# A change to a kernel

A Trainium2 kernel in Tile. Each change is traced through the code before it is run; then its result is given, and at the end why.

## The inputs

From the reference program:

~~~python
D_MODEL = 1024
BATCH = 1
SEQ = 1024
DEPTH = 2
CHUNK = 64
Q_BLOCK = 128
NORM_EPS = 1e-6
SB_HEADS = 8
SB_HEAD_DIM = 64
SB_WIDTH = SB_HEADS * SB_HEAD_DIM
POOL_WINDOWS = (2, 4, 8, 16)
POOL_GROUPS = len(POOL_WINDOWS)
POOL_WIDTH = D_MODEL - SB_WIDTH
POOL_GROUP_DIM = POOL_WIDTH // POOL_GROUPS
EVEN_IN_WIDTH = 3 * SB_WIDTH + POOL_WIDTH
EVEN_MIX_WIDTH = SB_WIDTH + POOL_WIDTH
GLA_HEADS = 4
GLA_KEY_WIDTH = D_MODEL // 2
GLA_VALUE_WIDTH = D_MODEL
GLA_KEY_DIM = GLA_KEY_WIDTH // GLA_HEADS
GLA_VALUE_DIM = GLA_VALUE_WIDTH // GLA_HEADS
GLA_GATE_RANK = 16
GLA_TAU = 16.0
ODD_IN_WIDTH = 2 * GLA_KEY_WIDTH + 2 * GLA_VALUE_WIDTH + GLA_GATE_RANK
FFN_HIDDEN = 2816
CONV_WIDTH = 3
N_EVEN = (DEPTH + 1) // 2
N_ODD = DEPTH // 2
kernel_name = "hybrid_stickbreak_pool_gla_convffn"
_drawn_inputs = setup_inputs
def setup_inputs(seed: int = 0) -> dict:
    key = jax.random.key(seed)
    ks = jax.random.split(key, 20)
    f32 = jnp.float32
    def nrm(k, shape, scale):
        return jax.random.normal(k, shape, f32) * scale
    return {
        "x": nrm(ks[0], (BATCH, SEQ, D_MODEL), 1.0),
        "mix_norm_even": 1.0 + nrm(ks[1], (N_EVEN, D_MODEL), 0.02),
        "w_in_even": nrm(ks[2], (N_EVEN, D_MODEL, EVEN_IN_WIDTH), D_MODEL ** -0.5),
        "sb_q_gain": 1.0 + nrm(ks[3], (N_EVEN, SB_HEAD_DIM), 0.02),
        "sb_k_gain": 1.0 + nrm(ks[4], (N_EVEN, SB_HEAD_DIM), 0.02),
        "pool_w": nrm(ks[5], (N_EVEN, POOL_GROUPS, POOL_GROUP_DIM, POOL_GROUP_DIM), POOL_GROUP_DIM ** -0.5),
        "pool_scale": 1.0 + nrm(ks[6], (N_EVEN, POOL_WIDTH), 0.1),
        "w_out_even": nrm(ks[7], (N_EVEN, EVEN_MIX_WIDTH, D_MODEL), EVEN_MIX_WIDTH ** -0.5),
        "mix_norm_odd": 1.0 + nrm(ks[8], (N_ODD, D_MODEL), 0.02),
        "w_in_odd": nrm(ks[9], (N_ODD, D_MODEL, ODD_IN_WIDTH), D_MODEL ** -0.5),
        "gla_w_a2": nrm(ks[10], (N_ODD, GLA_GATE_RANK, GLA_KEY_WIDTH), GLA_GATE_RANK ** -0.5),
        "gla_b_a": nrm(ks[11], (N_ODD, GLA_KEY_WIDTH), 0.01),
        "gla_o_gain": 1.0 + nrm(ks[12], (N_ODD, GLA_VALUE_DIM), 0.02),
        "w_out_odd": nrm(ks[13], (N_ODD, GLA_VALUE_WIDTH, D_MODEL), GLA_VALUE_WIDTH ** -0.5),
        "ffn_norm": 1.0 + nrm(ks[14], (DEPTH, D_MODEL), 0.02),
        "ffn_w_up": nrm(ks[15], (DEPTH, D_MODEL, 2 * FFN_HIDDEN), D_MODEL ** -0.5),
        "ffn_conv_w": nrm(ks[16], (DEPTH, CONV_WIDTH, 2 * FFN_HIDDEN), CONV_WIDTH ** -0.5),
        "ffn_conv_b": nrm(ks[17], (DEPTH, 2 * FFN_HIDDEN), 0.01),
        "ffn_w_down": nrm(ks[18], (DEPTH, FFN_HIDDEN, D_MODEL), FFN_HIDDEN ** -0.5),
    }
def setup_inputs(seed=0):
    import zlib
    import numpy as np
    out = dict(_drawn_inputs(seed))
    spreads = {}
    factors = {'mix_norm_even': 2.816,
     'sb_q_gain': 8.0,
     'sb_k_gain': 8.0,
     'mix_norm_odd': 3.473,
     'gla_b_a': 22.145,
     'gla_o_gain': 21.871,
     'ffn_norm': 2.878,
     'ffn_conv_b': 6.012}
    for name, (base, spread) in spreads.items():
        noise = np.random.default_rng([zlib.crc32(name.encode()), seed]).standard_normal(out[name].shape)
        drawn = base * np.exp(spread * noise) if base else spread * noise
        out[name] = __import__('jax').numpy.asarray(drawn.astype(out[name].dtype))
    for name, factor in factors.items():
        out[name] = (out[name] * factor).astype(out[name].dtype)
    return out
~~~

## The kernel

This version passes the check below. Parts that the changes do not touch are left out, as marked.

~~~python
import itertools
from contextlib import ExitStack
from types import SimpleNamespace
import numpy as np
import concourse.bass as bass
import concourse.tile as tile
from concourse import mybir
from concourse.masks import make_identity
from concourse._compat import with_exitstack
F32 = mybir.dt.float32
R32 = mybir.dt.float32r
AF = mybir.ActivationFunctionType
ALU = mybir.AluOpType
P = 128
T = 1024
D = 1024
KT = D // P
NT = T // P
EPS = 1e-6
MASK = 1e30
HEADS = 8
HD = 64
NPAIR = HEADS // 2
POOLG = 4
HALO = 16
GH = 4
GDK = 128
GDV = 256
RANK = 16
NCH = T // 64
TAU = 16.0
FH = 2816
FT = FH // P
FGROUP = 2
C_MIXE = 0
C_FFN0 = 8
C_MIXO = 16
C_FFN1 = 24
C_QG = 32
C_KG = 33
C_PS = 34
C_BA = 38
C_OG = 42
C_CONV = 44
NPAR = C_CONV + 2 * 4 * 2 * FT
# ... lines 46 to 68 left out
):
    nc = tc.nc
    V, S, G, PE = nc.vector, nc.scalar, nc.gpsimd, nc.tensor
    PSUM = bass.MemoryType.PSUM
    ctx.enter_context(tc.manual_schedule(engines={mybir.EngineType.PE}))
    const = ctx.enter_context(tc.tile_pool(name="const", bufs=1))
    wpool = ctx.enter_context(tc.tile_pool(name="wpool", bufs=2))
    hpool = ctx.enter_context(tc.tile_pool(name="hpool", bufs=16))
    small = ctx.enter_context(tc.tile_pool(name="small", bufs=2))
    xpool = ctx.enter_context(tc.tile_pool(name="xpool", bufs=11))
    psum = ctx.enter_context(tc.tile_pool(name="psum", bufs=1, space=PSUM))
    dram = ctx.enter_context(tc.tile_pool(name="dram", bufs=1, space=bass.MemoryType.DRAM))
    def slot(dtype, name):
        return xpool.tile([P, T], dtype, tag="x", name=name)
    turns = {}
    def share_out(**uses):
        turns.clear()
        turns.update({u: itertools.cycle(b) for u, b in uses.items()})
    def bank(tag):
        return psum.tile([P, 512], F32, tag=f"bank{next(turns[tag])}", name=tag)
    share_out(lin=(0, 1), z=(2, 3), t=(4, 5), d=(6, 7))
    HALVES = [slice(0, 512), slice(512, 1024)]
    ORDER = [0, 4, 1, 5, 2, 6, 3, 7]
    def load_split(src, pool=None, tags=("whi", "wlo", "wraw"), eng=None, nb=2, raw=None, parts=None,
                   fetched=None):
        srcs = src if isinstance(src, list) else [src]
        n = sum(a.free_size() for a in srcs)
        pool = pool or wpool
        if fetched is not None:
            raw = fetched
        elif raw is None:
            raw = (pool if len(tags) > 2 else wpool).tile([P, n], F32, tag=tags[2] if len(tags) > 2 else "wraw",
                                                      name="wraw", bufs=2 if "draw" in tags else 1)
        hi = pool.tile([P, n], R32, tag=tags[0], name="whi", bufs=nb)
        lo = pool.tile([P, n], R32, tag=tags[1], name="wlo", bufs=nb)
        def fetch(cs):
            if not isinstance(src, list):
                nc.sync.dma_start(raw[:, cs], src[:, cs])
                return
            c = 0
            for a in src:
                to = raw[:, c:c + a.free_size()]
                nc.sync.dma_start(to if len(a.shape) == 2 else to.rearrange("p (m k) -> p m k", k=a.shape[2]), a)
                c += a.free_size()
        def part(cs):
            if fetched is None:
                fetch(cs)
            S.copy(hi[:, cs], raw[:, cs])
            (eng or V).tensor_tensor(lo[:, cs], raw[:, cs], hi[:, cs].bitcast(F32), op=ALU.subtract)
        if parts is not None:
            parts.extend(lambda cs=cs: part(cs) for cs in HALVES)
        else:
            part(slice(0, n))
        return hi, lo
    def mm3(out, w, a, first, last):
        (wh, wl), (ah, al) = w, a
        n = len(out)
        for i in range(n):
            PE.matmul(out[i], wh, ah[i], start=first, stop=False)
        for i in range(n):
            PE.matmul(out[i], wh, al[i], start=False, stop=False)
        for i in range(n):
            PE.matmul(out[i], wl, ah[i], start=False, stop=last)
    def halves(t):
        return [t[:, cs] for cs in HALVES]
    def run(*gens):
        for g in gens:
            for _ in g:
                pass
    class Filler:
        def __init__(self):
            self.gens, self.debt = [], 0.0
        def add(self, *gens):
            self.gens += gens
# ... lines 143 to 176 left out
    def primed(gen, load):
        c = next(gen)
        load()
        yield c
        yield from gen
    def linear(src, h, evac, tag, ks=None, eng=None, late=None):
        w = load_split(src, eng=eng) if not isinstance(src, tuple) else src
        ks = ks or list(range(KT))
        ps = [bank(tag), bank(tag)]
        for n, k in enumerate(ks):
            sl = slice(k * P, (k + 1) * P)
            mm3(ps, (w[0][:, sl], w[1][:, sl]), (halves(h[k][0]), halves(h[k][1])),
                n == 0, n == len(ks) - 1)
            yield 1.3
        if late is not None:
            late.append(lambda: [evac(cs, p) for cs, p in zip(HALVES, ps)])
            return
        for cs, p in zip(HALVES, ps):
            evac(cs, p)
    def linear_h(src, h, evac, ks=None, eng=None, tag="lin"):
        w = load_split(src, eng=eng) if not isinstance(src, tuple) else src
        ks = ks or list(range(KT))
        for cs in HALVES:
            ps = bank(tag)
            for n, k in enumerate(ks):
                sl = slice(n * P, (n + 1) * P)
                mm3([ps], (w[0][:, sl], w[1][:, sl]), ([h[k][0][:, cs]], [h[k][1][:, cs]]),
                    n == 0, n == len(ks) - 1)
                yield 0.65
            evac(cs, ps)
    class Norm:
        def __init__(self, gain_col, acc_tile, sq_tile, add_eng=None):
            self.col, self.acc_tile, self.sq_tile = gain_col, acc_tile, sq_tile
            self.h, self.add_eng = [], add_eng
        def add(self, x, parts=None):
            k = len(self.h)
            hi = hpool.tile([P, T], R32, tag="h", name="h_hi")
            lo = hpool.tile([P, T], R32, tag="h", name="h_lo")
            g = pcol(self.col + k)
            for cs in parts or [slice(0, T)]:
                S.activation(hi[:, cs], x[:, cs], AF.Copy, scale=g)
                V.scalar_tensor_tensor(lo[:, cs], x[:, cs], g, hi[:, cs].bitcast(F32), op0=ALU.mult,
                                       op1=ALU.subtract)
            self.h.append((hi, lo))
            if k == 0:
                self.acc = self.acc_tile()
                S.activation(self.acc, x, AF.Square)
                return
            sq = self.sq_tile()
            S.activation(sq, x, AF.Square)
            (self.add_eng or (V if k == KT - 1 else G)).tensor_tensor(self.acc, self.acc, sq, op=ALU.add)
        def stats(self, tag):
            st = bank(tag)
            for j in range(NT):
                PE.matmul(st[:, 2 * j:2 * j + 2], self.acc[:, j * P:(j + 1) * P], ones[:, 0:2],
                          start=True, stop=True, skip_group_check=True)
            rt = small.tile([P, NT], F32, tag="rt", name="rt")
            S.activation(rt, st[:, 0:2 * NT].rearrange("p (j c) -> p j c", c=2)[:, :, 0],
                         AF.Sqrt, scale=1.0 / D, bias=epsc)
            V.reciprocal(rstd_tok, rt)
            self.dg = self.sq_tile()
            V.tensor_tensor(self.dg.rearrange("p (j m) -> p j m", m=P),
                            ident.unsqueeze(1).to_broadcast([P, NT, P]),
                            rstd_tok.unsqueeze(2).to_broadcast([P, NT, P]), op=ALU.mult)
        def spread(self, tags):
            for cs in HALVES:
                bc = bank(next(tags))
                PE.matmul(bc, ones, self.dg[:, cs], start=True, stop=True)
                S.copy(rstd_bc[:, cs], bc)
    class NormBlocks(Norm):
        def __init__(self, layer, gain_col, acc_tile, sq_tile):
            Norm.__init__(self, gain_col, acc_tile, sq_tile)
            self.layer, self.n = layer, 0
            self.b11, self.b12, self.b21, self.b22 = [], [], [], []
        def block(self, src, g=None):
            t = hpool.tile([P, T], R32, tag="h", name="blk")
            hi, lo = t[:, 0:512], t[:, 512:T]
            S.activation(hi, src, AF.Copy, scale=g)
            V.scalar_tensor_tensor(lo, src, g, hi.bitcast(F32), op0=ALU.mult, op1=ALU.subtract)
            return t
        def add(self, m, x):
            xs[m] = dram.tile([P, T], F32, tag=f"xs{self.layer}_{m}", name="xs")
            nc.sync.dma_start(xs[m], x)
            g = pcol(self.col + m)
            if m < KT // 2:
                self.b11.append(self.block(x[:, 0:512], g))
                self.b12.append(self.block(x[:, 512:T], g))
            else:
                self.b21.append(self.block(x[:, 0:512], g))
                self.b22.append(self.block(x[:, 512:T], g))
            self.n += 1
            sq = self.acc_tile() if self.n == 1 else self.sq_tile()
            S.activation(sq, x, AF.Square)
            if self.n == 1:
                self.part = sq
            elif self.n < KT - 1:
                G.dma_start(self.part, sq, accum_op=ALU.add)
            elif self.n == KT - 1:
                self.acc = sq
            else:
                V.tensor_tensor(self.acc, self.acc, sq, op=ALU.add)
                V.tensor_tensor(self.acc, self.acc, self.part, op=ALU.add)
            if m < KT // 2:
                S.activation(x, x, AF.Copy, scale=g)
    prm = const.tile([P, NPAR], F32, name="prm")
    nc.sync.dma_start(prm[:, 0:C_CONV], par[:, 0:C_CONV])
    cntc = const.tile([P, 4, 16], F32, name="cntc")
    ident = const.tile([P, P], F32, name="ident")
    make_identity(nc, ident)
    ones = const.tile([P, P], F32, name="ones")
    G.memset(ones, 1.0)
    epsc = const.tile([P, 1], F32, name="epsc")
    G.memset(epsc, EPS)
    ind2 = const.tile([P, 2], F32, name="ind2")
# ... lines 291 to 293 left out
    rstd_bc = const.tile([P, T], F32, name="rstd_bc")
    rstd_tok = const.tile([P, NT], F32, name="rstd_tok")
    nbig = const.tile([P, P], R32, name="nbig")
    later = const.tile([P, P], R32, name="later")
    def pcol(c):
        return prm[:, c:c + 1]
    ev = ExitStack()
    ep = ev.enter_context(tc.tile_pool(name="even", bufs=2, reuse_waits="tile"))
    def etile(tag, dtype=F32, n=T, bufs=2):
        return ep.tile([P, n], dtype, tag=tag, name=tag, bufs=bufs)
# ... lines 304 to 307 left out
    S.activation(nbig, ident, AF.Copy, scale=-MASK)
    norm = Norm(C_MIXE, lambda: slot(F32, "nacc"), lambda: etile("kl"), V)
# ... lines 310 to 353 left out
    loaded = {}
    def load(name, src, **kw):
        loaded[name] = load_split(src, **kw)
    def qk_prep(p, start=None, then=None):
        if start is not None:
            qg = slot(F32, "qg")
        else:
            pair = qd, kd = [[dram.tile([P, T], F32, tag=f"{n}{p}_{i}", name=n) for i in range(2)] for n in "qk"]
        sc = small.tile([P, 2, NT, 2], F32, tag="sc", name="sc")
        sqs = {}
        def square(i, cs, ps):
            sqs[i, cs.start] = sq = etile("sq", F32, 512, 2)
            S.activation(sq, ps, AF.Square)
        def stats(i):
            st = bank("t" if start is None else "d")
            for j in range(NT):
                sq = sqs[i, 512 * (j // 4)]
                PE.matmul(st[:, 2 * j:2 * j + 2], sq[:, (j % 4) * P:(j % 4 + 1) * P], ind2,
                          start=True, stop=True, skip_group_check=True)
            rb = rstd_tok.unsqueeze(2).to_broadcast([P, NT, 2])
            V.tensor_tensor(sc[:, i], st[:, 0:16].rearrange("p (j c) -> p j c", c=2), rb, op=ALU.mult)
            V.tensor_tensor(sc[:, i], sc[:, i], rb, op=ALU.mult)
        def q_evac(cs, ps):
            g = pcol(C_QG)
            if start is not None:
                S.activation(qg[:, cs], ps, AF.Copy, scale=g)
                square(0, cs, ps)
                return
            t = etile("hq", R32, T, 1)
            S.activation(t[:, 0:512], ps, AF.Copy, scale=g)
            V.scalar_tensor_tensor(t[:, 512:T], ps, g, t[:, 0:512].bitcast(F32), op0=ALU.mult, op1=ALU.subtract)
            square(0, cs, ps)
            for i in range(2):
                nc.sync.dma_start(qd[i][:, cs], t[:, HALVES[i]].bitcast(F32))
        kg = etile("kg", F32, T, 1)
        def k_evac(cs, ps):
            S.activation(kg[:, cs], ps, AF.Copy, scale=pcol(C_KG))
            square(1, cs, ps)
# ... lines 392 to 412 left out
        S.activation(sf, sf, AF.Sqrt, scale=1.0 / HD, bias=epsc)
        V.reciprocal(sf, sf)
        V.tensor_tensor(sc, sc, rstd_tok.unsqueeze(1).unsqueeze(3).to_broadcast([P, 2, NT, 2]), op=ALU.mult)
        qsc = small.tile([P, 2, NT * 2], F32, tag="qsc", name="qsc", bufs=3)
# ... lines 417 to 428 left out
        for i, cs in enumerate(HALVES):
# ... lines 430 to 457 left out
        for cs in parts:
# ... lines 459 to 496 left out
    def pool_out(g, late=False):
        ob = o_b[g]
        gh, gl = load_split(poolw[g], ep, ("gh", "gl"), nb=1, fetched=praw[g])
        if late:
            ph, pl = (hpool.tile([P, T], R32, tag="h", name=n) for n in ("ph", "pl"))
        else:
            ph, pl = (wpool.tile([P, T], R32, tag=t, name=n) for t, n in (("whi", "ph"), ("wlo", "pl")))
# ... lines 504 to 507 left out
        for cs in HALVES:
# ... lines 509 to 512 left out
        if not late:
            o_d[g] = dram.tile([P, T], F32, tag=f"ob{g}", name="ob")
# ... lines 515 to 517 left out
    first, last = [5, 6, 0, 1, 2, 7], [4, 3]
    def out_w(m):
        return [woe[m][:, P:6 * P], wol[0][:, m * P:(m + 1) * P]]
    def split_h(k):
        if k - NPAIR in o_d:
            return load_split(o_d[k - NPAIR], hpool, ("h", "h"), nb=16, eng=G)
        src = o_a[k] if k < NPAIR else o_b[k - NPAIR]
        mh = hpool.tile([P, T], R32, tag="h", name="mh")
        ml = hpool.tile([P, T], R32, tag="h", name="ml")
        S.copy(mh, src)
        V.tensor_sub(ml, src, mh.bitcast(F32))
        return mh, ml
# ... lines 530 to 563 left out
    def out_tile(m, w, both=False):
        x[m] = slot(F32, "x")
        nc.sync.dma_start(x[m], xT[m * P:(m + 1) * P, :])
        for css in [HALVES] if both else [[cs] for cs in HALVES]:
            pss = [bank("lin") for _ in css]
            for n, k in enumerate((0, 7, 6, 1, 2, 5)):
                sl = slice(first.index(k) * P, (first.index(k) + 1) * P)
                mm3(pss, (w[0][:, sl], w[1][:, sl]), [[t[:, cs] for cs in css] for t in mix[k]], n == 0, n == 5)
                yield 0.65 * len(css)
            for cs, ps in zip(css, pss):
                V.tensor_tensor(x[m][:, cs], x[m][:, cs], ps, op=ALU.add)
# ... lines 575 to 608 left out
        S.activation(z, z, AF.Sigmoid, scale=qsc[:, 0, col:col + 1])
    def weights(u):
        n, pt, z, first_ = u.n, u.pt, u.z, u.above is None
        if not first_:
            V.tensor_copy(pt[:, n:n + 1], u.above.pt[:, 0:1])
        pr = pt[:, 0:n][:, ::-1]
        V.tensor_tensor_scan(pr, pr, z[:, ::-1], 1.0 if first_ else u.above.pt[:, 0:1],
                             op0=ALU.mult, op1=ALU.bypass)
        u.bt = etile("bt", F32, 512, 2)
        V.tensor_tensor(u.bt[:, 0:n], z, pt[:, 1:n + 1], op=ALU.mult)
    def transpose(u):
# ... lines 620 to 623 left out
        at = u.grp["at"]
        if u.c not in at:
            at[u.c] = (ep.tile([P, 4, 256], R32, tag="ath", name="ath"),
                       ep.tile([P, 4, 256], R32, tag="atl", name="atl"))
# ... lines 628 to 632 left out
    def outputs(grp):
        p, a, g, at = grp["p"], grp["a"], grp["g"], grp["at"]
# ... lines 635 to 644 left out
        vl = small.tile([P, 256], F32, tag="ov", name="ov", bufs=1)
# ... lines 646 to 651 left out
        pss = [bank("lin"), bank("lin"), bank("t"), bank("t")]
# ... lines 653 to 658 left out
        for cs, ps in zip(HALVES, pss[0:2]):
            q_evac(cs, ps)
        for cs, ps in zip(HALVES, pss[2:4]):
# ... lines 662 to 674 left out
    share_out(lin=(0, 1), z=(2, 3, 6), t=(4, 5), d=(7,))
    def pool_pair(g, then):
        return [(pool_in(g, lambda: load(("x", g - 1), wxb[g - 1], eng=G)), 10.4), (pool_in(g - 1, then), 10.4)]
# ... lines 678 to 687 left out
    RATES = [0.915, 0.656, 0.822, 0.93, 0.975, 0.8, 0.743]
    F1, F2 = 0.442, 0.5
    FIX = 0
# ... lines 691 to 696 left out
    LAG = 2
    N = len(units)
    for s in range(-LAG, N):
# ... lines 700 to 728 left out
        fl.fill(rate * (1 - F1 - F2))
    w_last = load_split(out_w(KT - 1), ep, ("qs", "kh"))
    fl.drain()
    outputs(pend)
    mix[NPAIR - 1] = split_h(NPAIR - 1)
    run(out_tile(KT - 1, w_last))
    share_out(lin=(0, 1), z=(2, 3), t=(4, 5), d=(6, 7))
    xs = [None] * KT
    norm = NormBlocks(0, C_FFN0, lambda: slot(F32, "nacc"), lambda: slot(F32, "nsq"))
    ws = [load_split([woe[:, :, 0:P].rearrange("m p k -> p m k")]), load_split(wol[1])]
    ev.close()
    def add_tiles(ws, acts, tags, ms):
        n = len(ws)
        pss = {m: [bank(next(tags)), bank(next(tags))] for m in ms}
        for i, cs in enumerate(HALVES):
            for m in ms:
                sl = slice(m * P, (m + 1) * P)
                for k in range(n):
                    mm3([pss[m][i]], (ws[k][0][:, sl], ws[k][1][:, sl]),
                        ([acts[k][0][:, cs]], [acts[k][1][:, cs]]), k == 0, k == n - 1)
                V.tensor_tensor(x[m][:, cs], x[m][:, cs], pss[m][i], op=ALU.add)
    def accumulate(ws, acts, tags, after=None):
        for m in range(KT):
            add_tiles(ws, acts, tags, [m])
            if after is not None:
                after(m)
    def winograd(up, nm, wt, us, tm):
        T0, T1 = HALVES
        def ut(name, n=T, dtype=R32):
            return up.tile([P, n], dtype, name=name, tag=name)
        raw_g, s12, s34 = (ut(n, T, F32) for n in ("raw_g", "s12", "s34"))
        s12h, s12l, s34h, s34l, a22 = (ut(n) for n in ("s12h", "s12l", "s34h", "s34l", "a22"))
        A, raws = {}, {}
        def load_g(i):
            nc.sync.dma_start(raw_g, wt(i)[1])
        def load_a(i):
            raws[i] = wpool.tile([P, T], F32, tag="wraw", name="wraw", bufs=1)
            nc.sync.dma_start(raws[i], wt(i)[0])
        def load_s4(i):
            nc.sync.dma_start(s34[:, T1], wt(i)[0][:, T1])
        loads = (load_g, load_a, load_s4)
        def sums(i):
            V.tensor_tensor(s12[:, T0], raw_g[:, T0], raw_g[:, T1], op=ALU.add)
            V.tensor_tensor(s12[:, T1], raws[i][:, T0], s12[:, T0], op=ALU.subtract)
            G.dma_start(s34[:, T1], s12[:, T1], accum_op=ALU.add)
            V.tensor_tensor(s34[:, T0], raws[i][:, T0], raw_g[:, T0], op=ALU.subtract)
        def split_a11(i, to=None):
            A[i] = to or [wpool.tile([P, T], R32, tag=n, name=n) for n in ("whi", "wlo")]
            split(*A[i], raws[i])
        def split(hi, lo, src):
            S.copy(hi, src)
            V.tensor_sub(lo, src, hi.bitcast(F32))
        def split_s12():
            split(s12h, s12l, s12)
        def split_s34():
            split(s34h, s34l, s34)
        def split_a22():
            split(a22[:, T0], a22[:, T1], raw_g[:, T1])
        def prod(a, rt, ps, first=True):
            for k in range(4):
                sl = slice(k * P, (k + 1) * P)
                (wh, wl), (ah, al) = (a[0][:, sl], a[1][:, sl]), (rt[k][:, T0], rt[k][:, T1])
                for n, (w, m) in enumerate(((wh, ah), (wh, al), (wl, ah))):
                    PE.matmul(ps, w, m, start=first and k == 0 and n == 0, stop=k == 3 and n == 2,
                              skip_group_check=True)
        ngain = small.tile([P, 4], F32, tag="ngain", name="ngain", bufs=1)
        S.activation(ngain, prm[:, nm.col + 4:nm.col + 8], AF.Copy, scale=-1.0)
        rhs = {n: [None] * 4 for n in ("T1", "T2", "T3", "T4")}
        def rblock(n, k):
            if n == "T4" and k < 3:
                t = slot(R32, "T4")
            elif n == "T1":
                t = hpool.tile([P, T], R32, tag="h", name="blk")
            else:
                t = ut(f"{n}_{k}")
            src = {"T1": x[k][:, T0], "T3": x[k][:, T1], "T2": x[k + 4][:, T1], "T4": x[k + 4][:, T0]}[n]
            split(t[:, T0], t[:, T1], src)
            rhs[n][k] = t
        def rsums(k):
            lo_, hi_, g, ng = x[k], x[k + 4], pcol(nm.col + k + 4), ngain[:, k:k + 1]
            V.tensor_tensor(lo_[:, T0], lo_[:, T1], lo_[:, T0], op=ALU.subtract)
            V.scalar_tensor_tensor(lo_[:, T1], hi_[:, T1], g, lo_[:, T1], op0=ALU.mult, op1=ALU.subtract)
            V.scalar_tensor_tensor(hi_[:, T1], hi_[:, T1], ng, lo_[:, T0], op0=ALU.mult, op1=ALU.add)
            V.scalar_tensor_tensor(hi_[:, T0], hi_[:, T0], g, hi_[:, T1], op0=ALU.mult, op1=ALU.add)
        def scaled(dst, cs):
            V.tensor_tensor(dst, dst, rstd_bc[:, cs], op=ALU.mult)
        class Pair:
            def __init__(self, i):
                self.i = i
                tmp, self.ua, self.ug = tm[i % 2], us[2 * i % 3], us[(2 * i + 1) % 3]
                self.p1, self.u2, self.u3 = tmp[:, T0], tmp[:, T1], tmp[:, T0]
                self.A, self.B, self.C, self.D = (bank(t) for t in ("lin", "z", "t", "d"))
            def P1(self):
                self.ah, self.al = A.pop(self.i)
                prod((self.ah, self.al), nm.b11, self.A)
                S.copy(self.p1, self.A)
            def P5(self):
                prod((s12h[:, T0], s12l[:, T0]), rhs["T1"], self.B)
            def P6(self):
                prod((s12h[:, T1], s12l[:, T1]), rhs["T2"], self.A, False)
                S.copy(self.u2, self.A)
            def P2(self):
                prod((self.ah[:, T1], self.al[:, T1]), nm.b21, self.C)
                V.tensor_tensor(self.ua[:, T0], self.p1, self.C, op=ALU.add)
            def P7(self):
                prod((s34h[:, T0], s34l[:, T0]), rhs["T3"], self.A, False)
                S.copy(self.u3, self.A)
                V.tensor_tensor(self.ug[:, T1], self.u3, self.B, op=ALU.add)
            def P4(self):
                prod((a22[:, T0], a22[:, T1]), rhs["T4"], self.D)
            def D21(self):
                V.tensor_tensor(self.ug[:, T0], self.u3, self.D, op=ALU.add)
            def P3(self):
                prod((s34h[:, T1], s34l[:, T1]), nm.b22, self.B, False)
                V.tensor_tensor(self.ua[:, T1], self.u2, self.B, op=ALU.add)
        return SimpleNamespace(**{n: v for n, v in locals().items() if n in WNAMES.split()})
    WNAMES = 'load_g load_a load_s4 sums split split_a11 split_a22 split_s12 split_s34 rblock rsums scaled Pair raw_g s12 s34 s12h s12l s34h s34l'
    def ffn(layer, nm, after, ow, mixt, onward=None):
        ev = ExitStack()
        up = ev.enter_context(tc.tile_pool(name=f"up{layer}", bufs=1, reuse_waits="tile"))
        T0, T1 = HALVES
        def raw_a(i):
            raw = wpool.tile([P, T], F32, tag="wraw", name="wraw", bufs=1)
            nc.sync.dma_start(raw, wup[layer, i])
            hi = wpool.tile([P, T], R32, tag="whi", name="whi")
            lo = wpool.tile([P, T], R32, tag="wlo", name="wlo")
            S.copy(hi, raw)
            V.tensor_sub(lo, raw, hi.bitcast(F32))
            return raw, hi, lo
        us, tm = [], []
        w = winograd(up, nm, lambda i: (wup[layer, i], wup[layer, FT + i]), us, tm)
        sums, split, split_a11, split_a22 = w.sums, w.split, w.split_a11, w.split_a22
        split_s12, split_s34, load_g, load_a, load_s4 = w.split_s12, w.split_s34, w.load_g, w.load_a, w.load_s4
        rblock, rsums, scaled, Pair = w.rblock, w.rsums, w.scaled, w.Pair
        s12, s34, s12h, s12l, s34h, s34l = w.s12, w.s34, w.s12h, w.s12l, w.s34h, w.s34l
        loads = (load_g, load_a, load_s4)
        def conv(m, u, c):
            b = C_CONV + (layer * 2 * FT + m) * 4
            S.activation(c, u, AF.Identity, scale=pcol(b + 2), bias=pcol(b + 3))
            V.scalar_tensor_tensor(c[:, 1:], u[:, :T - 1], pcol(b + 1), c[:, 1:],
                                   op0=ALU.mult, op1=ALU.add)
            V.scalar_tensor_tensor(c[:, 2:], u[:, :T - 2], pcol(b), c[:, 2:],
                                   op0=ALU.mult, op1=ALU.add)
        AHEAD = 3
        first = []
        for i, hl, raw, tag in ((0, (s12h, s12l), s12, "lin"), (FT, (s34h, s34l), s34, "z")):
            nc.sync.dma_start(raw, wup[layer, i])
            split(*hl, raw)
            first.append((hl, [bank(tag), bank(tag)]))
        def plain_tile(w, ps, n):
            k = ORDER[n]
            rt = (nm.b11[k], nm.b12[k]) if k < 4 else (nm.b21[k - 4], nm.b22[k - 4])
            sl = slice(k * P, (k + 1) * P)
            mm3(ps, (w[0][:, sl], w[1][:, sl]), ([t[:, T0] for t in rt], [t[:, T1] for t in rt]),
                n == 0, n == KT - 1)
        def first_tile(n):
            for w, ps in first:
                plain_tile(w, ps, n)
        def plain(i, tags, amid=None):
            w, ps = raw_a(i)[1:], [bank(t) for t in tags]
            for n in range(KT):
                plain_tile(w, ps, n)
                if n == 4 and amid is not None:
                    amid()
            return ps
        otags = itertools.cycle("td")
        add_tiles(ow, mixt, otags, ORDER[:AHEAD])
        for n, m in enumerate(ORDER):
            if n >= AHEAD:
                add_tiles(ow, mixt, otags, [m])
            nm.add(m, x[m])
            if n >= AHEAD:
                first_tile(n - AHEAD)
        for k in range(4):
            rsums(k)
            for n in ("T4", "T2", "T3"):
                rblock(n, k)
        for n in range(KT - AHEAD, KT):
            first_tile(n)
        nm.stats("t")
        ps = plain(1, "td", lambda: nm.spread(iter("dt")))
        def evacuate(ps):
            us.append(slot(F32, "u"))
            for cs, b in zip(HALVES, ps):
                V.tensor_tensor(us[-1][:, cs], b, rstd_bc[:, cs], op=ALU.mult)
        for b in [b for _, b in first] + [ps]:
            evacuate(b)
        ps = plain(FT + 1, ("lin", "z"))
        for k in range(4):
            rblock("T1", k)
        for ld in loads:
            ld(2)
        split_a22()
        sums(2)
        split_a11(2)
        split_s12()
        split_s34()
        tm += [slot(F32, "tm") for _ in range(2)]
        cs_ = [slot(F32, "c") for _ in range(3)]
        acts = []
        down = []
        def first_down():
            for f, raw in ((0, s12), (1, s34)):
                w = load_split(wdn[layer, f])
                nc.sync.dma_start(raw, acts[f])
                t = [hpool.tile([P, T], R32, tag="h", name="act") for g in ("ahi", "alo")]
                S.copy(t[0], raw)
                V.tensor_sub(t[1], raw, t[0].bitcast(F32))
                down.append((w, t))
        for i in range(FT):
            nx = i + 1 < FT
# ... lines 940 to 946 left out
            else:
                further = i + 2 < FT
                if i == 2:
                    p = Pair(i)
                    p.P1()
                ua, ug = p.ua, p.ug
# ... lines 953 to 991 left out
            act = dram.tile([P, T], F32, tag=f"act{layer}_{i}", name="act")
# ... lines 993 to 997 left out
        ev.close()
        ev = ExitStack()
        dn = ev.enter_context(tc.tile_pool(name=f"dn{layer}", bufs=2, reuse_waits="tile"))
        tags = itertools.cycle(("lin", "z", "t", "d"))
        f = 0
        for gi, n in enumerate(DGROUPS):
            last = gi == len(DGROUPS) - 1
            ws, hl = [], []
            for _ in range(n):
                if gi == 0:
                    w, t = down[f]
                else:
                    w = load_split(wdn[layer, f], dn, ("dhi", "dlo", "draw"), nb=6)
                    a32 = dn.tile([P, T], F32, tag="a32", name="a32")
                    nc.sync.dma_start(a32, acts[f])
                    if last:
                        t = [wpool.tile([P, T], R32, tag=g, name="act") for g in ("whi", "wlo")]
                    else:
                        t = [hpool.tile([P, T], R32, tag="h", name="act") for g in ("ahi", "alo")]
                    S.copy(t[0], a32)
                    G.tensor_tensor(t[1], a32, t[0].bitcast(F32), op=ALU.subtract)
                ws.append(w)
                hl.append(t)
                f += 1
            if last and onward is not None:
                then = onward(lambda src: load_split(src, dn, ("dhi", "dlo", "draw"), nb=6))
                accumulate(ws, hl, itertools.cycle(("z", "t", "d")),
                           lambda m: (after(m), next(then) if m >= 3 else None))
                for c in range(2):
                    raw = dn.tile([P, wov0.shape[2]], F32, tag="draw", name="draw", bufs=2)
                    ahead.append(load_split(wov0[c], raw=raw))
                run(then)
            else:
                accumulate(ws, hl, tags, after if last else None)
        ev.close()
    DGROUPS = [2, 3, 3, 3, 3, 3, 3, 2]
    n0 = norm
    norm = Norm(C_MIXO, lambda: slot(F32, "nacc"), lambda: slot(F32, "nsq"), V)
    n0.sq_tile = lambda: slot(F32, "ndg")
    late = []
    ahead = []
    k32s = {}
    def onward(load):
        return linear(load(wok[0]), norm.h, lambda cs, ps: V.tensor_tensor(
            k32s[0][:, cs], ps, rstd_bc[:, cs], op=ALU.mult), "lin",
            late=late)
    norm.sq_tile = lambda: slot(F32, "nsq")
    ffn(0, n0, lambda m: norm.add(x[m], HALVES if m == KT - 1 else None), ws, [mix[k] for k in last], onward)
    ev = ExitStack()
    op = ev.enter_context(tc.tile_pool(name="odd", bufs=1, reuse_waits="tile"))
    h = norm.h
    def t32(name, shape=(P, T)):
        return op.tile(list(shape), F32, tag="t32", name=name, bufs=3)
    alow = op.tile([P, T], R32, name="alow")
    w2s = op.tile([P, GH * GDK], R32, name="w2s")
    gate, qhl, vhl, sr = {}, {}, {}, {}
    atok = small.tile([P, NT, RANK], F32, tag="atok", name="atok", bufs=1)
    def k_proj(hd, **kw):
        k32 = k32s[hd] = t32("k32")
        yield from linear(wok[hd], h, lambda cs, ps: V.tensor_tensor(
            k32[:, cs], ps, rstd_bc[:, cs], op=ALU.mult), "lin", **kw)
    def q_proj(hd):
        q32 = t32("q32")
        yield from linear(woq[hd], h, lambda cs, ps: V.scalar_tensor_tensor(
            q32[:, cs], ps, GDK ** -0.5, rstd_bc[:, cs], op0=ALU.mult, op1=ALU.mult), "z")
        qh = op.tile([P, T], R32, tag="qh", name="qh")
        ql = op.tile([P, T], R32, tag="ql", name="ql")
        S.copy(qh, q32)
        V.tensor_sub(ql, q32, qh.bitcast(F32))
        qhl[hd] = (qh, ql)
    def r_proj(hd, f):
        r32 = slot(F32, "r32")
        yield from linear(wor[2 * hd + f], h, lambda cs, ps: V.tensor_tensor(
            r32[:, cs], ps, rstd_bc[:, cs], op=ALU.mult), ("lin", "z")[f])
        S.activation(r32, r32, AF.Silu)
        sr[hd, f] = r32
    def r_proj_h(hd, f):
        r32 = sr[hd, f] = slot(F32, "r32")
        def evac(cs, ps):
            V.tensor_tensor(r32[:, cs], ps, rstd_bc[:, cs], op=ALU.mult)
            S.activation(r32[:, cs], r32[:, cs], AF.Silu)
        yield from linear_h(wor[2 * hd + f], h, evac, tag="z")
    def v_proj(hd, wt=None):
        n = GDV + (RANK if hd == 0 else 0)
        wt = wt or [load_split(wov[hd - 1][c]) for c in range(2)]
        vh = [op.tile([P, 4, GDV], R32, tag="vm", name="vh", bufs=4) for _ in range(2)]
        vl = [op.tile([P, 4, GDV], R32, tag="vm", name="vl", bufs=4) for _ in range(2)]
        vhl[hd] = (vh, vl)
        for j in range(NT):
            ps = bank("td"[j % 2] if hd == 0 else "tz"[j % 2])
            ts_ = slice(j * P, (j + 1) * P)
            for k in range(KT):
                wh, wl = wt[k // 4]
                sl = slice((k % 4) * n, (k % 4 + 1) * n)
                PE.matmul(ps[:, 0:n], h[k][0][:, ts_], wh[:, sl], start=k == 0, stop=False)
                PE.matmul(ps[:, 0:n], h[k][0][:, ts_], wl[:, sl], start=False, stop=False)
                PE.matmul(ps[:, 0:n], h[k][1][:, ts_], wh[:, sl], start=False, stop=k == KT - 1)
            yield 2.6
            rs = rstd_tok[:, j:j + 1]
            dh, dl = vh[j // 4][:, j % 4], vl[j // 4][:, j % 4]
            S.activation(dh, ps[:, 0:GDV], AF.Copy, scale=rs)
            V.scalar_tensor_tensor(dl, ps[:, 0:GDV], rs, dh.bitcast(F32), op0=ALU.mult, op1=ALU.subtract)
            if hd == 0:
                S.activation(atok[:, j], ps[:, GDV:n], AF.Copy, scale=rs)
# ... lines 1102 to 1113 left out
        for jh, cs in enumerate(HALVES):
# ... lines 1115 to 1120 left out
    def gates(hd):
        ba = pcol(C_BA + hd)
        l1, l2 = t32("l1"), t32("l2")
        for i, cs in enumerate(HALVES):
            gp = bank("lin")
            PE.matmul(gp, w2s[:, hd * GDK:(hd + 1) * GDK], alow[:, cs], start=True, stop=True)
            S.activation(l1[:, cs], gp, AF.Abs, bias=ba)
            V.tensor_scalar(l2[:, cs], gp, ba, 0.0, op0=ALU.add, op1=ALU.min)
        S.activation(l1, l1, AF.Sigmoid)
        S.activation(l1, l1, AF.Ln)
        yield
        lv = l1.rearrange("p (c t) -> p c t", t=64)
        mv = l2.rearrange("p (c t) -> p c t", t=64)
        dec = small.tile([P, NCH], F32, tag="dec", name="dec")
        V.tensor_tensor(dec, lv[:, :, 0], mv[:, :, 0], op=ALU.add)
        V.tensor_tensor(lv[:, :, 0:63], lv[:, :, 1:64], mv[:, :, 1:64], op=ALU.add)
        G.memset(lv[:, :, 63:64], 0.0)
        for c in range(NCH):
            rev = lv[:, c, ::-1]
            V.tensor_tensor_scan(rev, ones[:, 0:64], rev, 0.0, op0=ALU.mult, op1=ALU.add)
        V.tensor_tensor(dec, dec, lv[:, :, 0], op=ALU.add)
        S.activation(l1, l1, AF.Exp, scale=1.0 / TAU)
        S.activation(dec, dec, AF.Exp, scale=1.0 / TAU)
        gate[hd] = (l1, dec)
    def keys(hd):
        k32, (e, _) = k32s[hd], gate[hd]
        V.tensor_tensor(k32, k32, e, op=ALU.mult)
        kdh = op.tile([P, NT, GDK], R32, tag="kdh", name="kdh")
        kdl = op.tile([P, NT, GDK], R32, tag="kdl", name="kdl")
        for jh in range(2):
            tp = bank("td"[jh])
            for jj in range(4):
                j = 4 * jh + jj
                PE.transpose(tp[:, jj * P:(jj + 1) * P], k32[:, j * P:(j + 1) * P], ident)
            dh = kdh[:, 4 * jh:4 * jh + 4].rearrange("p j d -> p (j d)")
            dl = kdl[:, 4 * jh:4 * jh + 4].rearrange("p j d -> p (j d)")
            S.copy(dh, tp)
            V.tensor_sub(dl, tp, dh.bitcast(F32))
        return kdh, kdl
    def recur(hd, kd, fl, us):
# ... lines 1161 to 1163 left out
        ss = small.tile([P, NT], F32, tag="ss", name="ss")
        st_prev = None
        todo = None
        def read(j, sh, sl_):
            po = bank("t")
            ts_ = slice(j * P, (j + 1) * P)
            shf, slf = sh.rearrange("p a d -> p (a d)"), sl_.rearrange("p a d -> p (a d)")
            PE.matmul(po, qh[:, ts_], shf, start=True, stop=False)
            PE.matmul(po, ql[:, ts_], shf, start=False, stop=False)
            PE.matmul(po, qh[:, ts_], slf, start=False, stop=True)
            oj = oraw[j // 4][:, j % 4]
            S.copy(oj[0:64], po[0:64, 0:GDV])
            S.copy(oj[64:128], po[64:128, GDV:512])
            jk = small.tile([P, GDV], F32, tag="ov", name="junk", bufs=1)
            S.activation(jk, oj, AF.Square, accum_out=ss[:, j:j + 1])
        for j in range(NT):
            sh = op.tile([P, 2, GDV], R32, tag="sh", name="sh", bufs=2)
            sl_ = op.tile([P, 2, GDV], R32, tag="sl", name="sl", bufs=2)
            for half in range(2):
# ... lines 1183 to 1189 left out
                st = op.tile([P, GDV], F32, tag="state", name="state", bufs=2)
# ... lines 1191 to 1205 left out
    def gated(hd, oraw, ss, pool=None, tag="vm", nb=4):
        S.activation(ss, ss, AF.Sqrt, scale=1.0 / GDV, bias=epsc)
        V.reciprocal(ss, ss)
        for j in range(NT):
            oj = oraw[j // 4][:, j % 4]
            if j < NT // 2:
                S.activation(oj, oj, AF.Copy, scale=ss[:, j:j + 1])
            else:
                G.tensor_scalar(oj, oj, ss[:, j:j + 1], 0.0, op0=ALU.mult, op1=ALU.add)
        mixt = []
        for f in range(2):
            mixt.append([(pool or op).tile([P, T], R32, tag=tag, name=n, bufs=nb) for n in ("mh", "ml")])
        for jh, cs in enumerate(HALVES):
            yield mixt
            tps = [bank("t"), bank("d")]
            for jj in range(4):
                for f in range(2):
                    PE.transpose(tps[f][:, jj * P:(jj + 1) * P], oraw[jh][:, jj, f * P:(f + 1) * P], ident)
            for f in range(2):
                r = sr[hd, f]
                V.scalar_tensor_tensor(r[:, cs], tps[f], pcol(C_OG + f), r[:, cs],
                                       op0=ALU.mult, op1=ALU.mult)
                S.copy(mixt[f][0][:, cs], r[:, cs])
                V.tensor_sub(mixt[f][1][:, cs], r[:, cs], mixt[f][0][:, cs].bitcast(F32))
    def out_weights(hd):
        return [load_split(woo[2 * hd]), load_split(woo[2 * hd + 1], op, ("dhi", "dlo"), nb=1)]
    k32s[0] = t32("k32")
# ... lines 1233 to 1244 left out
    for _ in range(3):
        next(q)
    run(g)
    for _ in range(3):
        next(q)
    run(gates(0))
    run(q, r_proj(0, 0))
    rr = r_proj(0, 1)
    for _ in range(4):
# ... lines 1254 to 1257 left out
    for hd in range(GH):
# ... lines 1259 to 1261 left out
        if hd < GH - 1:
            q = q_proj(hd + 1)
            if hd:
                run(r_proj(hd, 1), k_proj(hd + 1))
            else:
                for _ in range(4):
                    next(q)
            g = gated(hd, oraw, ss)
            mixt = next(g)
            run(g)
            gt = gates(hd + 1)
            next(gt)
            run(q)
            accumulate(out_weights(hd), mixt, itertools.cycle(("t", "d", "lin", "z")),
                       lambda m: run(gt) if m == 2 else None)
            kd = keys(hd + 1)
            run(v_proj(hd + 1))
        else:
            r = r_proj_h(hd, 1)
            for _ in range(KT + 1):
                next(r)
            g = gated(hd, oraw, ss, hpool, "h", 16)
            mixt = next(g)
            next(g)
            run(r, g)
            ow = [load_split(woo[2 * hd]), load_split(woo[2 * hd + 1])]
    ev.close()
    nnorm = NormBlocks(1, C_FFN1, lambda: slot(F32, "nacc"), lambda: slot(F32, "nsq"))
    ffn(1, nnorm, lambda m: [nc.sync.dma_start(yT[m * P:(m + 1) * P, cs], x[m][:, cs]) for cs in HALVES],
        ow, mixt)
def _tiles(w):
    k, m = w.shape
    return np.ascontiguousarray(
        w.reshape(k // P, P, m // P, P).transpose(2, 1, 0, 3).reshape(m // P, P, k))
def _vtiles(w):
    k, m = w.shape
    return np.ascontiguousarray(
        w.reshape(2, 4, P, m // 256, 256).transpose(3, 0, 2, 1, 4).reshape(m // 256, 2, P, 1024))
def _cols(v):
    return v.reshape(-1, P).T
def kernel(**inputs):
    import concourse.bacc as _bacc
# ... lines 1304 to 1309 left out
    par = np.concatenate(
        [
            _cols(a["mix_norm_even"][0]), _cols(a["ffn_norm"][0]),
            _cols(a["mix_norm_odd"][0]), _cols(a["ffn_norm"][1]),
            np.tile(a["sb_q_gain"][0], 2)[:, None], np.tile(a["sb_k_gain"][0], 2)[:, None],
# ... lines 1315 to 1328 left out
        "wov0": v0, "wov": _vtiles(wio[:, 1280:2048]), "wor": _tiles(wio[:, 2048:3072]),
# ... lines 1330 to 1336 left out
    args = [nc.dram_tensor(k, v.shape, _mybir.dt.from_np(v.dtype), kind="ExternalInput").ap()
            for k, v in arrays.items()]
    out = nc.dram_tensor("out_yT", (D, T), _mybir.dt.from_np(np.dtype("float32")), kind="ExternalOutput").ap()
# ... lines 1340 to 1344 left out
~~~

## The check

Each version is built for the chip and then run in the instruction-level simulator with its race detector on. The run must end, and the outputs must be finite and agree with the reference within bounds. A version can fail by a data race, a semaphore race, a deadlock, NaN or inf, wrong values, a read of memory that it has not written, or a refusal by the build. The simulator fills memory that was never written with NaN and refuses most reads of bytes that still belong to an earlier tile. Tile gives a tile its slot at its first write; tiles of one tag take their slots in the order in which the code first writes them, while other ready work may be reordered; a deadlock over slots is found when the kernel is built. The race detector takes semaphore waits and drains, with what follows from them, as order. Queue order serves between TensorE's matmuls and transposes, except in the row-tile case below; on another engine it does not order a compute instruction's write after an earlier compute instruction's read, whatever the distance. It also counts as data races, when nothing orders them, two engines on one PSUM bank and 32-partition quadrant, reads included; two matmuls from different row tiles of one tiling mode into one bank and quadrant; and two Pool instructions in which different Q7 cores both read or both write the same 16 partitions, the cores being counted from each operand's start partition. A wait on an engine's compute instruction covers its earlier compute instructions. Most reads of SBUF or PSUM bytes last written under another tensor's name are refused, padding included.

## Change 1, to the kernel above

~~~diff
--- before.py
+++ after.py
@@ -214,9 +214,10 @@
             lo = hpool.tile([P, T], R32, tag="h", name="h_lo")
             g = pcol(self.col + k)
             for cs in parts or [slice(0, T)]:
-                S.activation(hi[:, cs], x[:, cs], AF.Copy, scale=g)
-                V.scalar_tensor_tensor(lo[:, cs], x[:, cs], g, hi[:, cs].bitcast(F32), op0=ALU.mult,
-                                       op1=ALU.subtract)
+                a = S.activation(hi[:, cs], x[:, cs], AF.Copy, scale=g)
+                b = V.scalar_tensor_tensor(lo[:, cs], x[:, cs], g, hi[:, cs].bitcast(F32), op0=ALU.mult,
+                                           op1=ALU.subtract)
+            self.last = a.ins, b.ins
             self.h.append((hi, lo))
             if k == 0:
                 self.acc = self.acc_tile()
@@ -225,6 +226,11 @@
             sq = self.sq_tile()
             S.activation(sq, x, AF.Square)
             (self.add_eng or (V if k == KT - 1 else G)).tensor_tensor(self.acc, self.acc, sq, op=ALU.add)
+        def behind(self):
+            st = ExitStack()
+            for ins in self.last:
+                st.enter_context(tc.issue_after(ins))
+            return st
         def stats(self, tag):
             st = bank(tag)
             for j in range(NT):
@@ -251,8 +257,9 @@
         def block(self, src, g=None):
             t = hpool.tile([P, T], R32, tag="h", name="blk")
             hi, lo = t[:, 0:512], t[:, 512:T]
-            S.activation(hi, src, AF.Copy, scale=g)
-            V.scalar_tensor_tensor(lo, src, g, hi.bitcast(F32), op0=ALU.mult, op1=ALU.subtract)
+            a = S.activation(hi, src, AF.Copy, scale=g)
+            b = V.scalar_tensor_tensor(lo, src, g, hi.bitcast(F32), op0=ALU.mult, op1=ALU.subtract)
+            self.last = a.ins, b.ins
             return t
         def add(self, m, x):
             xs[m] = dram.tile([P, T], F32, tag=f"xs{self.layer}_{m}", name="xs")
@@ -737,6 +744,7 @@
     norm = NormBlocks(0, C_FFN0, lambda: slot(F32, "nacc"), lambda: slot(F32, "nsq"))
     ws = [load_split([woe[:, :, 0:P].rearrange("m p k -> p m k")]), load_split(wol[1])]
     ev.close()
+    added = {}
     def add_tiles(ws, acts, tags, ms):
         n = len(ws)
         pss = {m: [bank(next(tags)), bank(next(tags))] for m in ms}
@@ -746,7 +754,7 @@
                 for k in range(n):
                     mm3([pss[m][i]], (ws[k][0][:, sl], ws[k][1][:, sl]),
                         ([acts[k][0][:, cs]], [acts[k][1][:, cs]]), k == 0, k == n - 1)
-                V.tensor_tensor(x[m][:, cs], x[m][:, cs], pss[m][i], op=ALU.add)
+                added[m] = V.tensor_tensor(x[m][:, cs], x[m][:, cs], pss[m][i], op=ALU.add).ins
     def accumulate(ws, acts, tags, after=None):
         for m in range(KT):
             add_tiles(ws, acts, tags, [m])
@@ -842,7 +850,7 @@
                 prod((s34h[:, T1], s34l[:, T1]), nm.b22, self.B, False)
                 V.tensor_tensor(self.ua[:, T1], self.u2, self.B, op=ALU.add)
         return SimpleNamespace(**{n: v for n, v in locals().items() if n in WNAMES.split()})
-    WNAMES = 'load_g load_a load_s4 sums split split_a11 split_a22 split_s12 split_s34 rblock rsums scaled Pair raw_g s12 s34 s12h s12l s34h s34l'
+    WNAMES = 'load_g load_a load_s4 sums split split_a11 split_a22 split_s12 split_s34 rblock rsums scaled Pair raw_g s12 s34 s12h s12l s34h s34l a22'
     def ffn(layer, nm, after, ow, mixt, onward=None):
         ev = ExitStack()
         up = ev.enter_context(tc.tile_pool(name=f"up{layer}", bufs=1, reuse_waits="tile"))
@@ -918,11 +926,12 @@
             rblock("T1", k)
         for ld in loads:
             ld(2)
-        split_a22()
-        sums(2)
-        split_a11(2)
-        split_s12()
-        split_s34()
+        with nm.behind():
+            split_a22()
+            sums(2)
+            split_a11(2)
+            split_s12()
+            split_s34()
         tm += [slot(F32, "tm") for _ in range(2)]
         cs_ = [slot(F32, "c") for _ in range(3)]
         acts = []
@@ -1023,9 +1032,10 @@
                 then = onward(lambda src: load_split(src, dn, ("dhi", "dlo", "draw"), nb=6))
                 accumulate(ws, hl, itertools.cycle(("z", "t", "d")),
                            lambda m: (after(m), next(then) if m >= 3 else None))
-                for c in range(2):
-                    raw = dn.tile([P, wov0.shape[2]], F32, tag="draw", name="draw", bufs=2)
-                    ahead.append(load_split(wov0[c], raw=raw))
+                with norm.behind():
+                    for c in range(2):
+                        raw = dn.tile([P, wov0.shape[2]], F32, tag="draw", name="draw", bufs=2)
+                        ahead.append(load_split(wov0[c], raw=raw))
                 run(then)
             else:
                 accumulate(ws, hl, tags, after if last else None)
@@ -1269,11 +1279,15 @@
             g = gated(hd, oraw, ss)
             mixt = next(g)
             run(g)
+            ow = out_weights(hd)
             gt = gates(hd + 1)
             next(gt)
             run(q)
-            accumulate(out_weights(hd), mixt, itertools.cycle(("t", "d", "lin", "z")),
-                       lambda m: run(gt) if m == 2 else None)
+            def scans(m):
+                if m == 2:
+                    with tc.issue_after(added[m]):
+                        run(gt)
+            accumulate(ow, mixt, itertools.cycle(("t", "d", "lin", "z")), scans)
             kd = keys(hd + 1)
             run(v_proj(hd + 1))
         else:
~~~

### Trace

**1. The diff, hunk by hunk.**
- `Norm.add`: keeps the last `S.activation` and `V.scalar_tensor_tensor` of a tile in `self.last`. Operands unchanged.
- `behind()`: enters `tc.issue_after(ins)` for both instructions, one on ScalarE and one on VectorE.
- `NormBlocks.block`: same record.
- `added = {}` and `added[m] = V.tensor_tensor(...).ins`: the VectorE add into `x[m]`, keyed by m. The second half overwrites the first.
- `WNAMES` gains `a22`.
- In `ffn`: `split_a22`, `sums(2)`, `split_a11(2)`, `split_s12`, `split_s34` go under `nm.behind()`.
- In the last down group: the two `ahead` loads go under `norm.behind()` (tags `draw`, `whi`, `wlo`).
- GLA loop, hd 0 to 2: `out_weights(hd)` moves above `gates(hd + 1)` (tags `wraw`, `whi`, `wlo`, `dhi`, `dlo`). The rest of `gt` runs under `tc.issue_after(added[2])`.

**2. New names.** `self.last` is set by every `add`. In `NormBlocks`, `add` calls `block` twice, so `last` names the second block of m = 7. In `ffn`, `nm.add` has run for all of `ORDER` before `behind()`. `norm` in the last down group is `Norm(C_MIXO, ...)` in layer 0, where `after(m)` is `norm.add`, called for m = 0..7 by `accumulate` before the `with`. In layer 1 `onward` is None, so that branch is skipped. `a22` is a local of `winograd`, so it is legal in the namespace, and as `w.a22` it has no reader in the printed code. `added[2]` is written in `add_tiles(…, [2])` before `after(2)`. All resolve.

**3. Can `nm.behind()` close a cycle?** The five helpers would have to be needed by the block of m = 7. That block reads `x[7]` and a fresh `h` tile; `hpool` has 16 slots and the eight adds use two each. The slots are freed by earlier users, whose readers lie earlier in PE order. The helpers write `a22`, `s12`, `s34`, their splits `s12h`, `s12l`, `s34h`, `s34l` and wpool tiles, none of them an input to that block. The edge follows code order and nothing before it waits on the helpers' outputs. No cycle there.

**4. Can `norm.behind()` close one?** The `ahead` copies and subtractions come after `norm.add(7)`. That add needs `x[7]`, hence the last group's matmuls, whose acts sit in `whi`/`wlo`. The `ahead` tiles take those slots afterwards anyway. `next(then)` for m = 3..7 uses the `dhi`/`dlo` weights loaded before. The PE steps left in `run(then)` read `norm.h`, not `ahead`. Closed by `load_split(wov0[c], raw=raw)` having no reader before `v_proj`.

**5. Moved `out_weights`.** For hd = 1 the `whi` order was r, k, q, out; now it is r, k, out, q. With two slots, out takes r's and q takes k's; both predecessors' matmuls are earlier on PE. `v_proj(2)` then needs both slots, after `accumulate`. `dhi` with nb=1 is last read by the accumulate of hd = 0. `wraw` has one slot but only the split reads it. For hd = 0, q's weights are already loaded after four `next(q)`, and out takes the other slot. No circular wait from the move.

**6. The scans edge: which `t32` tiles are live?** `t32` is `op.tile(..., tag="t32", bufs=3)`. Writes after `recur` at hd = 1, in code order:
- `run(r_proj(hd, 1), k_proj(hd + 1))` writes k32(2): slot one.
- `next(gt)` writes l1 and l2: slots two and three.
- `run(q)` writes q32 in the evacuation: a fourth tile.

Which of the first three can free its slot? k32(2) is read in `keys(hd + 1)`, after the accumulate. l1 is `gate[hd][0]`, also read by `keys`. Only l2 is free sooner: its last reads are `V.tensor_tensor(dec, lv[:, :, 0], mv[:, :, 0], ...)` and `V.tensor_tensor(lv[:, :, 0:63], lv[:, :, 1:64], mv[:, :, 1:64], ...)`. Both stand after the `yield`.

**7. How was that satisfied before?** Those two adds depend only on l1 and l2, written already. VectorE is not under the manual schedule (only PE is), so the scheduler could run them ahead of their code position, free l2, and let q32 be written. First-write order in `t32` was still kept.

**8. What does the new edge do?** Both adds are traced inside `with tc.issue_after(added[m])`, m = 2, on VectorE, the engine of `added[2]`. They must now follow the second-half add of `x[2]`. That add needs the m = 2 matmuls.

**9. Can the m = 2 matmuls issue while q32 lacks its slot?** PE keeps code order: q's matmuls, then m = 0, 1, 2. q's `linear(..., "z")` takes `[bank(tag), bank(tag)]`. With `z=(2, 3)` that is both bank2 and bank3, each with bufs=1. They are freed only when `V.scalar_tensor_tensor(q32[:, cs], ps, ...)` has read them. The accumulate's tags cycle `("t", "d", "lin", "z")`, two per m:
- m = 0: t, d; free to run.
- m = 1: lin, z; the z bank is 2 or 3, whichever the turn gives, and both still hold q's sums.
- m = 2: t, d, but behind m = 1 on PE.

So m = 1's second half waits for q's evacuation.

**10. The chain closed.** q's evacuation waits for a `t32` slot; that waits for the last reads of l2; those wait by the edge for `added[2]`; that waits for the m = 2 matmuls; those stand behind m = 1's z-bank matmuls; and these wait for q's evacuation. This is a cycle.

**11. Could something break it?** The last printed `share_out` is `z=(2, 3)`, and between q's allocation and the accumulate only `gates` (lin) takes banks. Another release from `t32` would need k32 or l1 read earlier; `keys` is their only remaining printed reader, and it comes later still. l2 cannot be written after q32, since `next(gt)` precedes `run(q)`. At hd = 0 k_proj(1) is in left-out lines, but hd = 1 is fully printed on this point. `recur` is partly left out and precedes all of this.

**12. Weighing.** The `behind()` edges and the moved weights close clean. The cycle in step 10 holds on every schedule, since it consists of slot, PE-order and added-edge dependencies. It is a slot deadlock, expected when the kernel is built, before any simulated value exists. The forecast is a deadlock.

Verdict before the run: it deadlocks (chance of passing: 4 in 100).

### Result

The version deadlocked.

~~~text
DeadlockException: Deadlock detected!
Tile q32_9952 (needed by I-10079, InstTensorScalarPtr from kernel.py::1071) is waiting for a slot of tag 't32' of pool 'odd' (bufs=3); all of that tag's slots are held by k32_9747, l1_10043, l2_10044.
Tile z_10102 (needed by I-10110, InstMatmult from kernel.py::127) is waiting for a slot of tag 'bank2' of pool 'psum' (bufs=1); all of that tag's slots are held by z_9959.
Tile wraw_10507 (needed by I-10510, InstDMACopy from kernel.py::106) is waiting for a slot of tag 'wraw' (without tag= or offset=, a tile's tag is its name) of pool 'wpool' (bufs=1); all of that tag's slots are held by wraw_10259.
Tile whi_10260 (needed by I-10263, InstTensorCopy from kernel.py::116) is waiting for a slot of tag 'whi' (without tag= or offset=, a tile's tag is its name) of pool 'wpool' (bufs=2); all of that tag's slots are held by whi_10032, whi_10254.
If the tiles on a line above must be live at the same time, raise bufs= for their tag or give some of them another tag.
  line 1354, in kernel: with _tile.TileContext(nc, schedule_with_timeline_sim=True) as tc:
~~~

## Trying a fix

Step 10 found this cycle. At hd = 0, q32_9952 waits for k32_9747, l1_10043 or l2_10044, while z_10102 waits for z_9959 in bank2. The wraw and whi waits follow. The two adds that read l2 can leave the `issue_after` block; the scans can stay.

~~~diff
--- before.py
+++ after.py
@@ -1139,5 +1139,4 @@
         S.activation(l1, l1, AF.Sigmoid)
         S.activation(l1, l1, AF.Ln)
-        yield
         lv = l1.rearrange("p (c t) -> p c t", t=64)
         mv = l2.rearrange("p (c t) -> p c t", t=64)
@@ -1145,4 +1144,5 @@
         V.tensor_tensor(dec, lv[:, :, 0], mv[:, :, 0], op=ALU.add)
         V.tensor_tensor(lv[:, :, 0:63], lv[:, :, 1:64], mv[:, :, 1:64], op=ALU.add)
+        yield
         G.memset(lv[:, :, 63:64], 0.0)
         for c in range(NCH):
~~~

Both last reads of l2 now stand before `run(q)` and outside the edge, so q32 gets l2's slot, the z banks drain and m = 1 can issue. The scans remain behind `added[2]`. `dec` is written earlier, but its tag has two slots and the older tile's readers likely lie in an earlier `recur`. The sums, operands and their order in l1 are unchanged. A later deadlock hidden by this one, around `v_proj` or layer 1, is the remaining risk. Chance of passing: 88 in 100.

The patched version passed the check.

The run confirms that moving the two adds in front of the `yield` cures the fault for the check, and no second fault appeared; the patched version was not run on a chip. It gives up one part of the change: these adds are no longer held behind `added[2]`. All calls share `gates`, so no other place needs mending. That `dec`'s older readers lie in an earlier `recur` was a guess at left-out lines, and hd = 0 rests on the tile ids.

## Why change 1 failed

A tile that needs a slot when all of its tag's slots are held waits for the last uses of an earlier tile of its tag. Where no other slot of the tag can come free, an added edge may therefore not put those uses behind work that itself waits, directly or through other slots, for the new tile to be written. `tc.issue_after` draws such an edge from each instruction traced in its block on the engine of the named one, whether or not data asks for it.

Before the change, only PE was manually ordered and VectorE was not. The two adds waited only for `l1`, `l2` and, in the first add, a slot for `dec`, so they could run ahead of their place in the code and give up the slot of `l2` in time.

On a chip. The build stops while the instructions are being ordered, so no program exists and nothing reaches a chip.

On a chip. The build stops while the instructions are being ordered, so no program exists and nothing reaches a chip.

The trace in hindsight. Steps 6 to 10 decided it. They ran the chain at hd = 1; the tile ids most likely place the reported stop at hd = 0, where four `next(q)` create q's tiles before `gates(1)` and the same chain holds.

Step 7 is false in "depend only on l1 and l2": the first add also writes `dec` and needs a slot for it. Step 11 is false in "between q's allocation and the accumulate only `gates` (lin) takes banks". At hd = 0 `gated` also takes t and d banks; at hd = 1 `gates` takes its banks before `run(q)`, so none are taken in between. Step 11 also calls `keys` the only remaining printed reader of l1, but the rest of `gates` still reads l1; `keys` is only the last. The chain is unaffected.

The message settles the open z bank of step 9 as `bank2` for the reported stop. Where `k_proj(1)` runs in the hd = 0 pass rests on left-out lines, but the message shows a `k32` holding a slot. The patched version passed with the scans still under the edge, so the edge on the two adds was the one that closed the cycle.

To carry over. When `tc.issue_after` delays instructions, list the tiles whose last uses they are, and check whether a tile that can get no other slot must be written before the work that the edge waits for, waits for banks included.
